# A change to a kernel

A Trainium2 kernel in raw Bass. Each change is traced through the code before it is run; then its result is given, and at the end why.

## The inputs

From the reference program:

~~~python
D_MODEL = 1024
BATCH = 1
SEQ = 512
DEPTH = 2
N_META = 16
BLOCK = 128
EPS = 1e-6
FOX_HEADS = 8
FOX_HEAD_DIM = 64
MLA_HEADS = 8
MLA_Q_RANK = 256
MLA_KV_RANK = 128
MLA_NOPE_DIM = 64
MLA_ROPE_DIM = 32
MLA_V_DIM = 64
ROPE_THETA = 10000.0
SWA_Q_HEADS = 8
SWA_KV_HEADS = 2
SWA_HEAD_DIM = 64
WINDOW = 128
N_BRANCH = 3
BRANCH_WIDTH = FOX_HEADS * FOX_HEAD_DIM
D_FF = 2816
CONV_WIDTH = 3
IN_SPLITS = (FOX_HEADS * FOX_HEAD_DIM, FOX_HEADS * FOX_HEAD_DIM, FOX_HEADS * FOX_HEAD_DIM, FOX_HEADS,
             MLA_Q_RANK, MLA_KV_RANK, MLA_ROPE_DIM,
             SWA_Q_HEADS * SWA_HEAD_DIM, SWA_KV_HEADS * SWA_HEAD_DIM, SWA_KV_HEADS * SWA_HEAD_DIM,
             N_BRANCH * D_MODEL)
IN_WIDTH = sum(IN_SPLITS)
kernel_name = 'hybrid_fox_mla_swa_convffn'
_drawn_inputs = setup_inputs
def setup_inputs(seed: int = 0) -> dict:
    key = jax.random.key(seed)
    ks = jax.random.split(key, 23)
    f32 = jnp.float32
    nrm = lambda k, shape, s: jax.random.normal(k, shape, f32) * s
    gain = lambda k, shape: 1.0 + 0.1 * jax.random.normal(k, shape, f32)
    return {
        'x': nrm(ks[0], (BATCH, SEQ, D_MODEL), 1.0),
        'meta_tokens': nrm(ks[1], (N_META, D_MODEL), 1.0),
        'norm1_g': gain(ks[2], (DEPTH, D_MODEL)),
        'w_in': nrm(ks[3], (DEPTH, D_MODEL, IN_WIDTH), D_MODEL ** -0.5),
        'fox_forget_b': 3.0 + 0.1 * jax.random.normal(ks[4], (DEPTH, FOX_HEADS), f32),
        'fox_q_g': gain(ks[5], (DEPTH, FOX_HEAD_DIM)),
        'fox_k_g': gain(ks[6], (DEPTH, FOX_HEAD_DIM)),
        'mla_q_a_g': gain(ks[7], (DEPTH, MLA_Q_RANK)),
        'mla_w_q_up': nrm(ks[8], (DEPTH, MLA_Q_RANK, MLA_HEADS * (MLA_NOPE_DIM + MLA_ROPE_DIM)), MLA_Q_RANK ** -0.5),
        'mla_kv_a_g': gain(ks[9], (DEPTH, MLA_KV_RANK)),
        'mla_w_kv_up': nrm(ks[10], (DEPTH, MLA_KV_RANK, MLA_HEADS * (MLA_NOPE_DIM + MLA_V_DIM)), MLA_KV_RANK ** -0.5),
        'mla_q_g': gain(ks[11], (DEPTH, MLA_NOPE_DIM + MLA_ROPE_DIM)),
        'mla_k_g': gain(ks[12], (DEPTH, MLA_NOPE_DIM + MLA_ROPE_DIM)),
        'swa_q_g': gain(ks[13], (DEPTH, SWA_HEAD_DIM)),
        'swa_k_g': gain(ks[14], (DEPTH, SWA_HEAD_DIM)),
        'swa_sinks': nrm(ks[15], (DEPTH, SWA_Q_HEADS), 0.5),
        'w_branch': nrm(ks[16], (DEPTH, N_BRANCH, BRANCH_WIDTH, D_MODEL), BRANCH_WIDTH ** -0.5),
        'w_o': nrm(ks[17], (DEPTH, D_MODEL, D_MODEL), D_MODEL ** -0.5),
        'norm2_g': gain(ks[18], (DEPTH, D_MODEL)),
        'ffn_w_up': nrm(ks[19], (DEPTH, D_MODEL, 2 * D_FF), D_MODEL ** -0.5),
        'ffn_conv_w': nrm(ks[20], (DEPTH, CONV_WIDTH, 2 * D_FF), CONV_WIDTH ** -0.5),
        'ffn_conv_b': nrm(ks[21], (DEPTH, 2 * D_FF), 0.02),
        'ffn_w_down': nrm(ks[22], (DEPTH, D_FF, D_MODEL), D_FF ** -0.5),
    }
def setup_inputs(seed=0):
    import zlib
    import numpy as np
    out = dict(_drawn_inputs(seed))
    spreads = {}
    factors = {'fox_forget_b': 31.056,
     'mla_q_a_g': 4.684,
     'mla_kv_a_g': 2.97,
     'mla_q_g': 4.521,
     'mla_k_g': 4.714,
     'swa_q_g': 2.956,
     'swa_k_g': 2.999,
     'swa_sinks': 26.602,
     'ffn_conv_b': 2.684,
     'fox_k_g': 3.095}
    for name, (base, spread) in spreads.items():
        noise = np.random.default_rng([zlib.crc32(name.encode()), seed]).standard_normal(out[name].shape)
        drawn = base * np.exp(spread * noise) if base else spread * noise
        out[name] = jnp.asarray(drawn.astype(out[name].dtype))
    for name, factor in factors.items():
        out[name] = (out[name] * factor).astype(out[name].dtype)
    return out
~~~

## The kernel

This version passes the check below. Parts that the changes do not touch are left out, as marked.

~~~python
import concourse.bass as bass
import numpy as np
from concourse import mybir
F32 = mybir.dt.float32
F32R = mybir.dt.float32r
ALU = mybir.AluOpType
ACT = mybir.ActivationFunctionType
P = 128
D = 1024
DEPTH = 2
SEQ = 512
META = 16
# ... lines 13 to 28 left out
JOBS = [(FOX, p) for p in range(PAIRS)] + [(SWA, p) for p in range(PAIRS)] + [(MLA, p) for p in range(PAIRS)]
# ... lines 30 to 52 left out
CC_ID = 0
CC_ONE = CC_ID + P
CC_PAIR = CC_ONE + P
CC_GF = CC_PAIR + P
CC_ZERO = CC_GF + GAINS
CC_FIRST = CC_ZERO + 1
CC_CS = CC_FIRST
CC_WIDE = CC_CS + T
CC_SWM = CC_WIDE + WIDE
CC_BAND = CC_SWM + SWM
CC_TRI = CC_BAND + 1
# ... lines 64 to 69 stand in the diff
G_STORED_IN_H = {4: 0, 5: 1, 6: 4, 7: 5}
Y_LAST = [4, 5, 6, 7, 0, 1, 2, 3]
STAT_LAG = 2
NORM_LAG = 4
RS_LEAD = 17
BEGIN = [65, 94, 122, 161, 192, 222, 250, 282, 319, 354, 384, 429]
ORDER = 'fk0 gF0 fv0 fq1 fk1 gF1 fk2 fq2 fv1 fk3 fv2 fq3 gF2 sq0 sk gF3 fv3 gF4 sq1 sq2 sv gF6 gF5 yF0 gF7 cq0 cq1 yF1 sq3 yF2 yF3 ckv yF4 yF6 mq0 yF5 mv0 mq1 yF7 gS0 mk0 gS2 mv1 mq2 gS1 gS3 mq3 yS0 mk1 yS1 mq4 gS4 mv2 mq5 yS2 gS5 mk2 gS6 mq6 yS3 gS7 mq7 yS4 yS7 yS5 mk3 gM0 mv3 gM6 gM4 yS6 gM1 gM5 gM7 gM2 gM3'
# ... lines 77 to 82 left out
ZEROS = 10
ZERO_AT = 17
FIRST_STAT = 1
FIRST_LEAD = 16
# ... lines 87 to 93 stand in the diff
    c[:, CC_ID:CC_ID + P] = np.eye(P)
    c[:, CC_ONE:CC_ONE + P] = 1.0
    c[:HD, CC_PAIR:CC_PAIR + HD] = 1.0
    c[HD:, CC_PAIR + HD:CC_PAIR + P] = 1.0
# ... lines 98 to 133 left out
        self.sem = nc.alloc_semaphore(name)
# ... lines 135 to 137 left out
    def tick(self, key, by=1):
        self.n += by
        self.marks[key] = self.n
        return by
    def at(self, *key):
        return self.known[key] if self.known else 1
class Tile:
    def __init__(self, kind, m, i):
        self.kind, self.m, self.i = kind, m, i
        self.nk = BLOCKS[kind]
        self.slot = i % 2
        self.freed = None
        self.joint = None
        self.n = None
        self.raw = None
def mixer_plan():
    tiles, order, start, end = [], [], {}, {}
    def tile(kind, m=0):
        t = Tile(kind, m, len(tiles))
        tiles.append(t)
# ... lines 158 to 166 left out
        kind, m = name.rstrip("0123456789"), int("0" + name.lstrip("abcdefghijklmnopqrstuvwxyzFSM"))
# ... lines 168 to 175 left out
    for s in range(2):
        mine = [t for t in tiles if t.slot == s]
        for before, after in zip(mine, mine[1:]):
            next_in_slot[before.i] = start[after.i]
    end_of = {(t.kind, t.m): end[t.i] for t in tiles}
# ... lines 181 to 183 left out
    def place(step):
        return step + ({"bank": None, "before": []},)
    raws = 0
    for t in tiles:
        if t.kind in NORMED:
            t.raw = raws % 3
            raws += 2 if t.kind == "mq" else 1
    normed = 0
    for t in tiles:
        e = end[t.i]
        put(e, 0, "done", t)
        if t.kind in NORMED:
            t.n = normed
            normed += 1
            if t.kind == "cq":
                if t.m == 0:
                    continue
                t.joint = tiles[t.i - 1]
            late = LATE.get(t.kind, 0)
# ... lines 203 to 209 stand in the diff
            job = t.m + job if job is not None else 2 * PAIRS + t.m // 2 if t.kind == "mq" else None
            if job is not None and job >= 2:
                at = max(at, BEGIN[job - 2] + ST_END)
            put(at, 6, "newton", t)
            put(at + 1, 6, "norm", t, 0)
            if t.kind in ("cq", "mk"):
                put(at + 2, 6, "norm", t, 1)
            if t.kind == "mq":
# ... lines 218 to 220 left out
            if t.kind == "mk" and t.m == 0:
                put(e - RS_LEAD, 4, *place(("RS", 0)))
                put(e - RS_LEAD + 1, 4, *place(("RS", 1)))
        if t.kind in ("fv", "sv", "mv"):
            late = LATE.get(t.kind, 0)
# ... lines 226 to 230 left out
        if t.kind == "ff":
            put(e + FIRST_STAT, -1, "layer stat", True)
            put(e - 6, -1, "layer stat", False)
            for step, at, rank in zip(("decay", "decay2", "extras", "extras2", "rope", "rope2"), START, (1, 7, 8, 4, 8, 8)):
                put(e + at, rank, step, 0)
            for n in range(ZEROS):
                put(ZERO_FIRST[n], 8, "zero", 0, n)
                put(ZERO_FIRST[-1] + 2 + 2 * n, 8, "zero", 1, n)
                put(ZERO_AT + ZERO_STEP * n, 8, "first zero", n)
# ... lines 240 to 246 left out
    for j, (br, p) in enumerate(JOBS):
        b = BEGIN[j]
        if br == MLA:
            if p < 2:
                put(b - M_LEAD - 9, 4, "ones", j)
# ... lines 252 to 279 left out
    plan = {"tiles": tiles, "order": order}
    for engine in ("pe", "dve", "act", "pool", "sp"):
# ... lines 282 to 284 left out
    turn, holder = 0, [None, None, None]
    for s in plan["pe"]:
        kind = s[0]
# ... lines 288 to 312 left out
        holder[turn] = takes
# ... lines 314 to 318 left out
        if t.kind in ("g", "y"):
# ... lines 320 to 334 left out
def build(nc, W, H, PRM, CST, POS, OUT, SCR, counts):
    plan = mixer_plan()
    tiles, order = plan["tiles"], plan["order"]
    LB = len(PLAN)
    at = [(nc.sbuf_base + 63) // 64 * 64]
# ... lines 340 to 381 left out
    at[0] = act_at
# ... lines 383 to 385 left out
    at[0] = mixer_end
    rawt = sb("rawt", [P, 3, T])
    sq_at = at[0]
    sq = sb("sq", [P, 2, T])
# ... lines 390 to 401 left out
    hsq = sq
# ... lines 403 to 406 left out
    cst = sb("cst", [P, CC_ALL])
    exact = sb("exact", [P, 2, P], F32R, offset=cst_at + 4 * CC_ONE)
# ... lines 409 to 416 left out
    unit = sb("unit", [P, 2])
    assert at[0] <= nc.sbuf_usable_end, (at[0], nc.sbuf_usable_end)
    ps = [nc.alloc_psum_tensor(f"ps{i}", [P, 1024], F32) for i in range(4)]
    banks = [ps[2][:, 0:512], ps[2][:, 512:1024], ps[3][:, 0:512]]
# ... lines 421 to 426 stand in the diff
    sq_lo = sqr[:, 1, :]
    cs = cst[:, CC_CS:CC_CS + T]
    CENTRE = 512 - TH
    SLOTS = (2, 3, 0, 1)
    DN_SLOTS = (2, 3, 0, 1, 0, 1, 2, 3)
    def full(slot):
        return ps[slot][:, CENTRE:CENTRE + T]
    def last_bank(m):
        return ps[SLOTS[m // 2]][:, m % 2 * 512:m % 2 * 512 + SEQ]
    def half(slot, j):
        return ps[slot][:, CENTRE + j * TH:CENTRE + (j + 1) * TH]
    signals = []
    def S(name):
        s = Signal(nc, name, counts)
        signals.append(s)
        return s
    s_first = nc.alloc_semaphore("first_constants_loaded")
# ... lines 444 to 453 left out
    residual_updated = S("residual_updated")
    residual_squared = S("residual_squared")
    sum_ready = S("sum_squares_ready")
    high_ready = S("high_part_ready")
    low_ready = S("low_part_ready")
# ... lines 459 to 466 stand in the diff
    layer_scale = S("layer_scale_ready")
    values_scaled = S("values_scaled")
    raw_taken = S("tile_scaled_down")
    query_turned = S("query_turned")
# ... lines 471 to 529 left out
    act_high = S("gated_high_part")
    act_low = S("gated_low_part")
    dve_step = S("dve_step")
    act_step = S("act_step")
    pool_step = S("pool_step")
# ... lines 535 to 540 stand in the diff
        if t.kind in NORMED:
            if t.kind == "cq" and t.m == 0:
                return copied, (t.i,)
            return (stat_copied if t.kind == "mq" else stat_taken), (t.i,)
        if t.kind in ("fv", "sv"):
# ... lines 546 to 552 left out
    for a, b in zip(tiles, tiles[2:]):
        previous[b.i] = a
    value_sets = ["fv0", "fv1", "fv2", "fv3", "sv0", "sv1", "mv0", "mv1", "mv2", "mv3"]
    def value_set(br, p):
        return value_sets.index({FOX: f"fv{p}", SWA: f"sv{p // 2}", MLA: f"mv{p}"}[br])
# ... lines 558 to 561 left out
    last_y = {t.m[0]: t.i for t in tiles if t.kind == "y"}
    stat_before, low_before, raw_before = {}, {}, {}
    prior, held, raws = None, {}, {}
    for t in tiles:
        if t.kind not in NORMED:
            continue
        places = [t.raw, (t.raw + 1) % 3] if t.kind == "mq" else [t.raw]
        raw_before[t.i] = [raws[i] for i in places if i in raws]
        for i in places:
            raws[i] = t.i
        if t.kind == "cq" and t.m == 0:
# ... lines 573 to 575 left out
        slots = (0, 1) if t.kind in ("cq", "mk") else (0,) if t.kind == "ckv" else (t.n % 2,)
# ... lines 577 to 602 left out
    def max_ranges(br, part):
        b = int(part[0])
        q = slice(META + (b - 1) * P, META + b * P)
        if part == "4a":
            return q, [(1, TH, 0)], cst[:, CC_WIDE:CC_WIDE + TH]
# ... lines 608 to 630 left out
    with block as blk:
        @blk.sync
        def _(sp):
# ... lines 634 to 647 left out
            sp.dma_start(cst[:, 0:CC_FIRST], CST[:, 0:CC_FIRST]).then_inc(s_first, 16)
            sp.dma_start(cst[:, CC_FIRST:CC_ALL], CST[:, CC_FIRST:CC_ALL]).then_inc(s_cst, 16)
# ... lines 650 to 652 left out
            for l in range(DEPTH):
# ... lines 654 to 677 left out
                last = len(JOBS) - 1
                sp.wait_ge(scores_ready.sem, scores_ready.at(l, last, 1, 4))
# ... lines 680 to 696 left out
        def _(pool):
            began = {"last": None}
            def settled():
                if began["last"]:
                    sem, n = began["last"]
# ... lines 702 to 717 left out
            def fill(t, lo, hi, i, e, c0, c1, value, by=1):
# ... lines 719 to 722 left out
                began["last"] = (pool_step.sem, pool_step.n)
# ... lines 724 to 733 left out
            began["last"] = (pool_step.sem, pool_step.n)
# ... lines 735 to 740 left out
            for l in range(DEPTH):
                n_blocks = 0
                for s in plan["pool"]:
# ... lines 744 to 762 left out
                    elif s[0] == "zero values":
# ... lines 764 to 768 left out
                        began["last"] = (pool_step.sem, pool_step.n)
# ... lines 770 to 772 left out
                        began["last"] = (pool_step.sem, pool_step.n)
# ... lines 774 to 792 left out
                    elif s[0] == "extras2":
# ... lines 794 to 800 left out
                        for e in range(2):
# ... lines 802 to 805 left out
                            began["last"] = (pool_step.sem, pool_step.n)
                            if br == SWA and p < 2:
# ... lines 808 to 810 left out
                                began["last"] = (pool_step.sem, pool_step.n)
# ... lines 812 to 819 left out
                    elif s[0] == "high":
                        t = s[1]
                        if t.kind in ("fq", "sq"):
                            j = FIRST_JOB[SWA if t.kind == "sq" else FOX] + t.m
                            i = j % 2
                            for e in range(2):
# ... lines 826 to 828 left out
                                nc.gpsimd.tensor_tensor(yq[own, i, e, :], q32[own, t.n % 2, :],
                                                        xq[own, i, e, :].bitcast(F32), ALU.subtract).then_inc(
                                    query_low.sem, query_low.tick((l, j, e)))
                                began["last"] = (query_low.sem, query_low.n)
                        elif t.kind == "fk":
                            j = t.m
                            i = j % 2
                            for e in range(2):
# ... lines 837 to 839 left out
                                nc.gpsimd.tensor_tensor(yk[other, i, e, 1:T + 1], q32[own, t.n % 2, :],
                                                        xk[own, i, e, 1:T + 1].bitcast(F32), ALU.subtract).then_inc(
                                    key_low.sem, key_low.tick((l, j, e)))
                                began["last"] = (key_low.sem, key_low.n)
                        elif t.kind == "sk":
                            pool.wait_ge(key_high.sem, key_high.at(l, "sk"))
                            settled()
                            nc.gpsimd.tensor_tensor(skl[:, :], q32[:, t.n % 2, :], skh[:, :].bitcast(F32),
                                                    ALU.subtract).then_inc(key_low.sem, key_low.tick((l, "sk")))
                            began["last"] = (key_low.sem, key_low.n)
                        elif t.kind == "cq":
                            for k in range(2):
                                pool.wait_ge(latent_high.sem, latent_high.at(l, "lat", k))
                                settled()
                                nc.gpsimd.tensor_tensor(latl[:, k, :], q32[:, k, :], lath[:, k, :].bitcast(F32),
                                                        ALU.subtract).then_inc(
                                    latent_ready.sem, latent_ready.tick((l, k)))
                                began["last"] = (latent_ready.sem, latent_ready.n)
                        elif t.kind == "ckv":
                            pool.wait_ge(latent_high.sem, latent_high.at(l, "lat", 2))
                            settled()
                            nc.gpsimd.tensor_tensor(latl[:, 2, :], q32[:, 0, :], lath[:, 2, :].bitcast(F32),
                                                    ALU.subtract).then_inc(
                                latent_ready.sem, latent_ready.tick((l, 2)))
                            began["last"] = (latent_ready.sem, latent_ready.n)
                        elif t.kind == "mq":
# ... lines 866 to 868 left out
                            nc.gpsimd.tensor_tensor(yq[0:MQ, j % 2, e, :], q32[0:MQ, t.n % 2, :],
                                                    xq[0:MQ, j % 2, e, :].bitcast(F32), ALU.subtract).then_inc(
                                query_low.sem, query_low.tick((l, j, e)))
                            began["last"] = (query_low.sem, query_low.n)
                        elif t.kind == "mk":
                            j = FIRST_JOB[MLA] + t.m
                            for e in range(2):
                                pool.wait_ge(key_high.sem, key_high.at(l, j, e))
                                settled()
                                nc.gpsimd.tensor_tensor(yk[0:MQ, j % 2, e, 1:T + 1], q32[0:MQ, e, :],
                                                        xk[0:MQ, j % 2, e, 1:T + 1].bitcast(F32),
                                                        ALU.subtract).then_inc(
                                    key_low.sem, key_low.tick((l, j, e)))
                                began["last"] = (key_low.sem, key_low.n)
                    elif s[0] == "head copy":
# ... lines 884 to 886 left out
                        nc.gpsimd.tensor_tensor(otl[:, ot_at(j), :], oraw[:, :], oth[:, ot_at(j), :].bitcast(F32),
                                                ALU.subtract).then_inc(heads_low.sem, heads_low.tick((l, j)))
                        began["last"] = (heads_low.sem, heads_low.n)
# ... lines 890 to 892 left out
        def _(act):
# ... lines 894 to 903 left out
            def guess_root(n, bias):
                follows(nc.scalar.activation(square[:, :], ssum[:, :], ACT.Ln, scale=1.0 / n, bias=bias))
                follows(nc.scalar.activation(rstd[:, :], square[:, :], ACT.Exp, scale=-0.5))
                return nc.scalar.activation(square[:, :], rstd[:, :], ACT.Square)
            def rsqrt_guess(key, slot, n):
                act.wait_ge(stat_ready.sem, stat_ready.at(*key))
                copy(ssum[:, :], full(slot)).then_inc(stat_copied.sem, stat_copied.tick(key))
# ... lines 911 to 919 left out
            for k in range(KD):
# ... lines 921 to 923 left out
                nc.scalar.activation(merged[:, k, :], h[:, k, :], ACT.Square).then_inc(
                    residual_squared.sem, residual_squared.tick((-1, "dn", k)))
            for l in range(DEPTH):
                for s in plan["act"]:
                    if s[0] == "layer stat":
                        if s[1] != (l == 0):
                            continue
                        logarithms()
                        act.wait_ge(ready_made.sem, ready_made.at())
                        rsqrt_guess((l, "n1"), 2, D).then_inc(guess_ready.sem, guess_ready.tick((l, "n1")))
                    elif s[0] == "done":
# ... lines 935 to 954 stand in the diff
                                act.wait_ge(heads_low.sem, heads_low.at(l - 1, len(JOBS) - 1))
                            copy(oraw[0:HEADS, :], full(t.slot)[0:HEADS, :]).then_inc(
                                logit_taken.sem, logit_taken.tick((l,)))
                            copy(krt[HD:P, :], full(t.slot)[HD:P, :]).then_inc(
                                rope_copied.sem, rope_copied.tick((l,)))
                        elif t.kind == "mv":
# ... lines 961 to 964 left out
                            copy(vt[:, 1:T + 1], full(t.slot)).then_inc(
                                values_copied.sem, values_copied.tick((l, t.kind, t.m)))
                    elif s[0] == "stat":
# ... lines 968 to 970 left out
                        if stat_before[t.i] is not None:
# ... lines 972 to 974 left out
                        if t.kind == "mq":
                            ins = rsqrt_guess((l, t.i), t.slot, n)
                        else:
                            act.wait_ge(stat_taken.sem, stat_taken.at(l, t.i))
                            ins = guess_root(n, epsb[:, 0:1] if t.kind == "mk" else 0.0)
# ... lines 980 to 1006 left out
                    elif s[0] == "high":
                        t = s[1]
                        here = q32[:, t.n % 2, :]
                        j = {"fq": 0, "fk": 0, "sq": PAIRS, "mk": 2 * PAIRS}.get(t.kind, -1)
                        j = FIRST_JOB[MLA] + t.m // 2 if t.kind == "mq" else t.m + j if j >= 0 else None
                        if j is not None:
# ... lines 1013 to 1018 left out
                        if t.kind in ("fq", "sq", "fk"):
# ... lines 1020 to 1032 left out
                        elif t.kind == "sk":
                            act.wait_ge(raw_taken.sem, raw_taken.at(l, t.i))
                            copy(skh[:, :], here).then_inc(key_high.sem, key_high.tick((l, "sk")))
                        elif t.kind == "cq":
                            for k in range(2):
                                act.wait_ge(raw_taken.sem, raw_taken.at(l, t.joint.i if k == 0 else t.i))
# ... lines 1039 to 1054 left out
                    elif s[0] == "kfill":
# ... lines 1056 to 1059 left out
                        act.wait_ge(key_low.sem, key_low.at(l, "sk"))
# ... lines 1061 to 1071 left out
                    elif s[0] == "rope":
                        act.wait_ge(rope_scaled.sem, rope_scaled.at(l))
                        nc.scalar.activation(krr[ROPE:HD, :], krt[HD:MQ, :], ACT.Square).then_inc(
# ... lines 1075 to 1081 left out
                    elif s[0] in ("VT", "VE"):
                        t, second, place = s[1], s[2], s[3]
                        n = value_sets.index(f"{t.kind}{t.m}") + second
                        last = s[0] == "VE"
# ... lines 1086 to 1134 left out
                    elif s[0] == "ST":
# ... lines 1136 to 1140 left out
                        before = pt_before(j, e, t)
                        if before is not None:
                            act.wait_ge(product_done.sem, product_done.at(l, *before))
# ... lines 1144 to 1171 left out
                def square_residual(which, k):
# ... lines 1173 to 1175 left out
                    nc.scalar.activation(hsq[:, k % 2, :], h[:, k, :], ACT.Square).then_inc(
# ... lines 1177 to 1211 left out
        def _(pe):
# ... lines 1213 to 1218 left out
            def gemm(n, slot, x_hi, x_lo, first, last, skip=0):
                a_hi, a_lo = weights(n)
                parts = [(half(slot, 0)[:, skip:TH], slice(skip, TH)), (half(slot, 1), slice(TH, T))]
                for j, (out, sl) in enumerate(parts):
                    a = nc.tensor.matmul(out, a_hi, x_hi[:, sl], start=first, stop=False)
# ... lines 1224 to 1226 left out
                for out, sl in parts:
                    ins = nc.tensor.matmul(out, a_lo, x_hi[:, sl], start=False, stop=last)
                return ins
            def gemm_in_bank(n, out, x_hi, x_lo, first, last):
                a_hi, a_lo = weights(n)
                a = nc.tensor.matmul(out, a_hi, x_hi, start=first, stop=False)
# ... lines 1233 to 1235 left out
                return nc.tensor.matmul(out, a_lo, x_hi, start=False, stop=last)
            def stat(slot, rhs, lhs, first=True, last=True):
                for j in range(2):
                    ins = nc.tensor.matmul(half(slot, j), lhs, rhs[:, j * TH:(j + 1) * TH], start=first, stop=last)
                return ins
            def bank_free(l, place):
                for name, key in place["before"]:
                    pe.wait_ge(by_name[name].sem, by_name[name].at(l, *key))
            for l in range(DEPTH):
# ... lines 1245 to 1248 left out
                for s in plan["pe"]:
                    if s[0] == "block":
# ... lines 1251 to 1258 left out
                        if t.kind == "mq":
                            pe.wait_ge(latent_ready.sem, latent_ready.at(l, k))
                            x_hi, x_lo = lath[:, k, :], latl[:, k, :]
                        elif t.kind in ("mk", "mv"):
                            pe.wait_ge(latent_ready.sem, latent_ready.at(l, 2))
                            x_hi, x_lo = lath[:, 2, :], latl[:, 2, :]
                        elif t.kind == "y":
                            j = FIRST_JOB[t.m[0]] + k
                            if j not in seen:
                                pe.wait_ge(heads_low.sem, heads_low.at(l, j))
                                seen.add(j)
# ... lines 1270 to 1272 left out
                        ins = gemm(l * LB + n_blocks, t.slot, x_hi, x_lo, k == 0, k == t.nk - 1,
                                   two_before if t.kind in ("g", "y") else 0)
                        n_blocks += 1
                        if k == t.nk - 1:
                            ins.then_inc(tile_ready.sem, tile_ready.tick((l, t.i)))
                    elif s[0] == "layer stat":
                        if s[1] != (l == 0):
# ... lines 1280 to 1296 stand in the diff
                            stat_ready.marks[(l, "sq", t.n - 1)] = stat_ready.n
                    elif s[0] == "RS":
                        j, place = s[1], s[2]
                        pe.wait_ge(rope_squared.sem, rope_squared.at(l))
                        bank_free(l, place)
                        nc.tensor.matmul(banks[place["bank"]][:, 0:TH], ones[ROPE:HD, :],
# ... lines 1303 to 1323 left out
                    elif s[0] in ("M", "MM"):
# ... lines 1325 to 1330 left out
                        if s[0] == "MM":
                            for e in range(2):
                                rows = rows_of(br, e)[0]
                                ins = nc.tensor.matmul(bank[0:META, 32 * e:32 * e + META], xq[rows, i, e, 0:META],
                                                       xk[rows, i, e, 1:1 + META], start=True, stop=True)
                            ins.then_inc(scores_made.sem, scores_made.tick((l, j, 1, "0")))
                        else:
                            e, part = s[2], s[3]
                            rows = rows_of(br, e)[0]
# ... lines 1340 to 1352 left out
                            for k0, nk, col in ranges:
                                ins = nc.tensor.matmul(bank[:, col:col + nk], xq[rows, i, e, q],
                                                       xk[rows, i, e, k0:k0 + nk], start=True, stop=True)
# ... lines 1356 to 1365 left out
                    elif s[0] in ("STM", "ST"):
# ... lines 1367 to 1382 left out
                        for e in range(2) if s[0] == "STM" else (s[2],):
# ... lines 1384 to 1390 left out
                            rows = rows_of(br, e)[1]
# ... lines 1392 to 1454 left out
                for m in range(2, KD):
                    slot = SLOTS[m % 4]
# ... lines 1457 to 1465 left out
                for t in range(2 * FT):
                    slot = SLOTS[t % 4]
# ... lines 1468 to 1480 left out
                    if t == 0:
                        pe.wait_ge(sum_ready.sem, sum_ready.at(l, "wo", KD - 1))
                        pe.wait_ge(residual_updated.sem, residual_updated.at(l, "wo", KD - 1))
                        stat(1, hsum[:, :], ones).then_inc(stat_ready.sem, stat_ready.tick((l, "n2")))
                for m in range(KD):
                    slot = DN_SLOTS[m]
# ... lines 1487 to 1500 left out
                    else:
                        before = max(i for i in range(m) if DN_SLOTS[i] == slot)
                        pe.wait_ge(residual_updated.sem, residual_updated.at(l, "dn", before))
# ... lines 1504 to 1511 left out
        def _(dve):
# ... lines 1513 to 1526 left out
            def newton(l, name, n, has_eps=False, out=rstd):
# ... lines 1528 to 1530 left out
                else:
                    ins = nc.vector.scalar_tensor_tensor(out=square[:, :], in0=ssum[:, :], scalar=n * EPS,
                                                         in1=square[:, :], op0=ALU.add, op1=ALU.mult)
                step(ins, l, "newton", name)
                nc.vector.scalar_tensor_tensor(out=out[:, :], in0=square[:, :], scalar=-3.0 * n, in1=rstd[:, :],
                                               op0=ALU.add, op1=ALU.mult).then_inc(
                    normed.sem, normed.tick((l, name)))
                dve.wait_ge(normed.sem, normed.at(l, name))
            def low_input(l, k):
                dve.wait_ge(high_ready.sem, high_ready.at(l, "n1", k))
                nc.vector.scalar_tensor_tensor(out=xl[:, k, :], in0=h[:, k, :], scalar=prm[:, l, PC_N1 + k:PC_N1 + k + 1],
                                               in1=xh[:, k, :].bitcast(F32), op0=ALU.mult, op1=ALU.subtract).then_inc(
                    low_ready.sem, low_ready.tick((l, "n1", k)))
            def low_of_merged(l, d):
                dve.wait_ge(merged_high.sem, merged_high.at(l, d))
                nc.vector.tensor_tensor(ml[:, d, :], merged[:, d, :], mh[:, d, :].bitcast(F32),
                                        ALU.subtract).then_inc(merged_low.sem, merged_low.tick((l, d)))
            def sum_square(l, which, k):
# ... lines 1549 to 1553 left out
                else:
                    dve.wait_ge(sum_ready.sem, sum_ready.at(l, which, k - 1))
                    nc.vector.tensor_tensor(hsum[:, :], hsum[:, :], squares, ALU.add).then_inc(
                        sum_ready.sem, sum_ready.tick((l, which, k)))
            def low_parts_taken(l, t):
                for b, i in low_before[t.i]:
                    if b.kind in ("fq", "sq"):
                        j = FIRST_JOB[SWA if b.kind == "sq" else FOX] + b.m
# ... lines 1562 to 1566 left out
                    elif b.kind == "sk":
                        dve.wait_ge(key_low.sem, key_low.at(l, "sk"))
                    elif b.kind in ("cq", "ckv"):
                        dve.wait_ge(latent_ready.sem, latent_ready.at(l, 2 if b.kind == "ckv" else i))
                    elif b.kind == "mq":
                        dve.wait_ge(query_low.sem, query_low.at(l, FIRST_JOB[MLA] + b.m // 2, b.m % 2))
                    else:
                        dve.wait_ge(key_low.sem, key_low.at(l, FIRST_JOB[MLA] + b.m, i))
            nc.vector.memset(epsb[:, :], EPS)
# ... lines 1576 to 1584 stand in the diff
                if k == 0:
                    high_part(0)
                    dve.wait_ge(s_hi, 1)
                    nc.vector.tensor_tensor(wl[0][:, :], raw[:, 0, :], wh[0][:, :].bitcast(F32), ALU.subtract).then_inc(
                        s_lo, 1)
# ... lines 1590 to 1595 left out
            for k in range(KD - 4, KD):
                sum_square(-1, "dn", k)
            dve.wait_ge(s_first, 16)
            for l in range(DEPTH):
                nc.vector.tensor_tensor(gain[:, l, :], prm[:, l, 0:GAINS], cst[:, CC_GF:CC_GF + GAINS], ALU.mult)
# ... lines 1601 to 1606 stand in the diff
                    if s[0] == "block":
                        advance(l, n_blocks)
                        n_blocks += 1
                    elif s[0] == "layer stat":
                        if s[1] != (l == 0):
                            continue
                        newton(l, "n1", D, out=lrstd)
                        nc.vector.tensor_scalar(teps[:, :], ssum[:, :], EPS / D, EPS * EPS, ALU.mult, ALU.add).then_inc(
                            layer_scale.sem, layer_scale.tick((l,)))
                        dve.wait_ge(layer_scale.sem, layer_scale.at(l))
# ... lines 1617 to 1631 stand in the diff
                        dve.wait_ge(squared.sem, squared.at(l, t.i))
                        nc.vector.tensor_tensor(sq_lo[rows, :], sq[rows, 1, :], sq_hi[rows, :].bitcast(F32),
                                                ALU.subtract).then_inc(
                            squares_split.sem, squares_split.tick((l, t.i)))
                    elif s[0] == "stat":
                        t = s[1]
                        if t.kind == "mk":
                            dve.wait_ge(stat_ready.sem, stat_ready.at(l, t.i))
                            dve.wait_ge(rope_summed.sem, rope_summed.at(l, 1))
                            dve.wait_ge(raw_taken.sem, raw_taken.at(l, stat_before[t.i]))
                            nc.vector.tensor_tensor(ssum[:, :], full(t.slot), rope_sum, ALU.add).then_inc(
                                stat_taken.sem, stat_taken.tick((l, t.i)))
                        elif t.kind != "mq":
                            dve.wait_ge(stat_ready.sem, stat_ready.at(l, t.i))
                            if stat_before[t.i] is not None:
                                dve.wait_ge(raw_taken.sem, raw_taken.at(l, stat_before[t.i]))
                            nc.vector.scalar_tensor_tensor(
                                out=ssum[:, :], in0=teps[:, :], scalar=float(MEAN_OF[t.kind]), in1=full(t.slot),
                                op0=ALU.mult, op1=ALU.add).then_inc(stat_taken.sem, stat_taken.tick((l, t.i)))
                    elif s[0] == "done":
                        t = s[1]
                        src = full(t.slot)
                        if t.kind in ("fv", "sv"):
# ... lines 1655 to 1662 left out
                        elif t.kind == "g":
# ... lines 1664 to 1666 left out
                            elif t.m[0] != FOX:
                                before = gate_before(t.m)
                                if before is None:
                                    dve.wait_ge(key_filled.sem, key_filled.at(l, FIRST_JOB[SWA] + 3))
                                else:
                                    dve.wait_ge(gate_used.sem, gate_used.at(l, "sum", *before))
# ... lines 1673 to 1675 left out
                        elif t.kind == "mq":
                            dve.wait_ge(tile_ready.sem, tile_ready.at(l, t.i))
                            main, turned = rawt[:, t.raw, :], rawt[:, (t.raw + 1) % 3, :]
                            for before in raw_before[t.i]:
                                dve.wait_ge(raw_taken.sem, raw_taken.at(l, before))
                            nc.vector.tensor_tensor(turned[HD:MQ, :], src[MQ:P, :], gq[MQ:P, :], ALU.mult)
                            dve.wait_ge(squared.sem, squared.at(l, t.i))
                            nc.vector.tensor_tensor(main[0:MQ, :], src[0:MQ, :], gq[0:MQ, :], ALU.mult).then_inc(
                                query_turned.sem, query_turned.tick((l, t.i)))
                        elif t.kind == "y":
# ... lines 1686 to 1689 left out
                            nc.vector.scalar_tensor_tensor(out=gate, in0=gate, scalar=1.0, in1=src, op0=ALU.add,
# ... lines 1691 to 1693 left out
                            if br != FOX:
                                nc.vector.tensor_tensor(merged[:, d, :], merged[:, d, :], gate, ALU.add).then_inc(
# ... lines 1696 to 1708 left out
                    elif s[0] == "decay2":
# ... lines 1710 to 1718 left out
                        nc.vector.tensor_tensor(nd[0:HEADS, 1, :], nld, nd[0:HEADS, 0, :].bitcast(F32),
                                                ALU.subtract).then_inc(decay_ready.sem, decay_ready.tick((l,)))
                    elif s[0] == "turn":
# ... lines 1722 to 1724 left out
                        nc.vector.tensor_tensor(main[HD:MQ, :], main[HD:MQ, :], turned[HD:MQ, :], ALU.add).then_inc(
# ... lines 1726 to 1762 left out
                    elif s[0] == "rope":
                        gk, first = gsb[:, 2, :], gsb[:, 3, :]
# ... lines 1765 to 1771 left out
                    elif s[0] == "rope2":
                        gk, first = gsb[:, 2, :], gsb[:, 3, :]
# ... lines 1774 to 1779 left out
                    elif s[0] in ("M", "MM"):
# ... lines 1781 to 1795 left out
                        else:
# ... lines 1797 to 1812 left out
                            nc.vector.tensor_tensor_reduce(sc, sc, mask, -1.0, start, ALU.add, ALU.min, dst).then_inc(
                                max_taken.sem, max_taken.tick((l, j, e, part)))
                    elif s[0] == "STM":
# ... lines 1816 to 1822 left out
                        nc.vector.tensor_tensor(sc, sc, mask, ALU.add).then_inc(
                            meta_masked.sem, meta_masked.tick((l, j)))
                    elif s[0] == "ST":
# ... lines 1826 to 1835 left out
                        nc.vector.tensor_tensor(sc, sc, cst[0:nk, a:a + n], ALU.add).then_inc(
# ... lines 1837 to 1851 left out
                def residual(which, k, slot, scalar):
                    dve.wait_ge(tile_ready.sem, tile_ready.at(l, which, k))
                    nc.vector.scalar_tensor_tensor(out=h[:, k, :], in0=full(slot), scalar=scalar, in1=h[:, k, :],
                                                   op0=ALU.mult, op1=ALU.add).then_inc(
# ... lines 1856 to 1861 left out
                for m in range(KD):
# ... lines 1863 to 1867 left out
                    nc.vector.scalar_tensor_tensor(out=xl[:, m, :], in0=h[:, m, :],
                                                   scalar=gain[:, l, PC_N2 + m:PC_N2 + m + 1],
                                                   in1=xh[:, m, :].bitcast(F32), op0=ALU.mult, op1=ALU.subtract).then_inc(
# ... lines 1871 to 1873 left out
                for f in range(FT):
                    for side, dst in ((0, cg), (1, cv)):
# ... lines 1876 to 1890 left out
                        nc.vector.scalar_tensor_tensor(
                            out=dst[:, skip + 2:T], in0=src[:, skip:T - 2], scalar=prm[:, l, cw:cw + 1],
                            in1=dst[:, skip + 2:T], op0=ALU.mult, op1=ALU.add).then_inc(
# ... lines 1894 to 1900 left out
                    nc.vector.tensor_tensor(al[:, f, skip:T], cv[:, f % 2, skip:T], ah[:, f, skip:T].bitcast(F32),
                                            ALU.subtract).then_inc(act_low.sem, act_low.tick((l, f)))
                for m in range(KD):
                    advance_by(FT)
                    if l + 1 == DEPTH:
                        dve.wait_ge(tile_ready.sem, tile_ready.at(l, "dn", m))
                        nc.vector.tensor_tensor(h[:, m, META:T], last_bank(m), h[:, m, META:T], ALU.add).then_inc(
# ... lines 1908 to 1920 left out
        at = {"fq": O_FQ, "fk": O_FK, "fv": O_FV, "cq": O_CQ, "ckv": O_CKV, "sq": O_SQ, "sk": O_SK, "sv": O_SV}
# ... lines 1922 to 2011 left out
~~~

## The check

Each version is built for the chip and then run in the instruction-level simulator with its race detector on. The run must end, and the outputs must be finite and agree with the reference within bounds. A version can fail by a data race, a semaphore race, a deadlock, NaN or inf, wrong values, a read of memory that it has not written, or a refusal by the build. The simulator fills memory that was never written with NaN and refuses most reads of bytes that still belong to an earlier tile.

## Change 1, to the kernel above

~~~diff
--- before.py
+++ after.py
@@ -64,6 +64,7 @@
 CC_T0 = CC_BAND + 2 * P
 CC_ALL = CC_T0 + SEQ
 MEAN_OF = {"fq": HD, "fk": HD, "sq": HD, "sk": HD, "cq": 2 * P, "ckv": P, "mq": MQ, "mk": MQ}
+SPLIT_SQUARES = ('mk', 'sq')
 NORMED = ("fq", "fk", "sq", "sk", "cq", "ckv", "mq", "mk")
 BLOCKS = {"ff": KD, "fq": KD, "fk": KD, "fv": KD, "cq": KD, "ckv": KD, "sq": KD, "sk": KD, "sv": KD,
           "mq": 2, "mk": 1, "mv": 1, "g": KD, "y": PAIRS}
@@ -87,7 +88,7 @@
 FIRST_STEP = 0.8
 START = [12, 16, 4, 18, 21, 26, 11]
 LAG = {('dve', 'layer stat'): 1, ('dve', 'M'): 1, ('dve', 'MM'): 1, ('act', 'O'): -1, ('pool', 'high'): 2, ('act', 'head copy'): 1, ('act', 'tanh'): -1, ('dve', 'rope2'): 1, ('dve', 'decay'): 1, ('dve', 'rope'): 2, ('act', 'inverse'): 4, ('dve', 'heads'): 2, ('act', 'VT'): -1, ('dve', 'join'): 1, ('dve', 'VT'): 1, ('pe', 'MM'): 1, ('dve', 'turn'): 1}
-LATE = {'sk': 2, 'cq': 2, 'fv': 1}
+LATE = {'sk': 2, 'cq': 2, 'fv': 1, 'sq': 1}
 def constants():
     c = np.zeros((P, CC_ALL), np.float32)
     i = np.arange(P)[:, None]
@@ -203,7 +204,7 @@
             put(min(e + STAT_LAG + late, next_in_slot[t.i] - 1), 3, "stat", t)
             if t.joint:
                 put(e + 1, 3, "join", t)
-            else:
+            if t.kind in SPLIT_SQUARES:
                 put(e + 1, 3, "split", t)
             at = e + NORM_LAG + late
             job = {"fq": 0, "fk": 0, "sq": PAIRS, "mk": 2 * PAIRS}.get(t.kind)
@@ -421,6 +422,7 @@
     heads_out = ps[3][:, 512:1024]
     ident = cst[:, CC_ID:CC_ID + P]
     ones = exact[:, 0, :].bitcast(F32)
+    pair = exact[:, 1, :].bitcast(F32)
     ones_r = exact[:, 0, :]
     pair_r = exact[:, 1, :]
     sq_hi = sqr[:, 0, :]
@@ -459,8 +461,8 @@
     copied = S("tile_copied")
     squared = S("tile_squared")
     squares_joined = S("latent_squares_joined")
-    squares_rounded = S("latent_squares_rounded")
     squares_split = S("squares_split")
+    ones_rounded = S("ones_rounded")
     stat_ready = S("statistic_ready")
     guess_ready = S("rsqrt_guess_ready")
     stat_copied = S("statistic_copied")
@@ -535,6 +537,13 @@
     by_name = {"stat_copied": stat_copied, "values_ended": values_ended, "max_taken": max_taken, "shift_placed": shift_placed, "values_placed": values_placed,
                "meta_probs_ready": meta_probs_ready, "probs_ready": probs_ready,
                "meta_heads_copied": meta_heads_copied, "rope_summed": rope_summed}
+    square_before, holder = {}, [None, None]
+    for t in tiles:
+        if t.kind in NORMED:
+            places = (0, 1) if t.kind in SPLIT_SQUARES else (t.n % 2,)
+            square_before[t.i] = sorted({holder[p] for p in places if holder[p] is not None})
+            for p in places:
+                holder[p] = t.n
     def frees(t):
         if t.kind == "ff":
             return rope_copied, ()
@@ -935,20 +944,18 @@
                         t = s[1]
                         if t.kind in NORMED:
                             act.wait_ge(tile_ready.sem, tile_ready.at(l, t.i))
-                            if t.n >= 1 and not t.joint:
-                                act.wait_ge(stat_ready.sem, stat_ready.at(l, "sq", t.n - 1))
+                            for before in square_before[t.i]:
+                                act.wait_ge(stat_ready.sem, stat_ready.at(l, "sq", before))
                             rows = slice(0, MQ) if t.kind == "mq" else slice(0, P)
+                            if t.kind in SPLIT_SQUARES:
+                                nc.scalar.activation(sq_hi[rows, :], full(t.slot)[rows, :], ACT.Square)
+                            place = 1 if t.kind in SPLIT_SQUARES else t.n % 2
+                            nc.scalar.activation(sq[rows, place, :], full(t.slot)[rows, :],
+                                                 ACT.Square).then_inc(squared.sem, squared.tick((l, t.i)))
                             if t.kind != "mq":
                                 for before in raw_before[t.i]:
                                     act.wait_ge(raw_taken.sem, raw_taken.at(l, before))
                                 copy(rawt[:, t.raw, :], full(t.slot)).then_inc(copied.sem, copied.tick((l, t.i)))
-                            if t.kind == "cq":
-                                nc.scalar.activation(sq[:, 1 - t.m, :], full(t.slot),
-                                                     ACT.Square).then_inc(squared.sem, squared.tick((l, t.i)))
-                            else:
-                                nc.scalar.activation(sq_hi[rows, :], full(t.slot)[rows, :], ACT.Square)
-                                nc.scalar.activation(sq[rows, 1, :], full(t.slot)[rows, :],
-                                                     ACT.Square).then_inc(squared.sem, squared.tick((l, t.i)))
                         elif t.kind == "ff":
                             act.wait_ge(tile_ready.sem, tile_ready.at(l, t.i))
                             if l > 0:
@@ -1280,17 +1287,30 @@
                             continue
                         if l == 0:
                             pe.wait_ge(s_first, 16)
+                            pe.wait_ge(ones_rounded.sem, ones_rounded.at(0))
                         pe.wait_ge(sum_ready.sem, sum_ready.at(l - 1, "dn", KD - 1))
                         stat(2, hsum[:, :], ones).then_inc(stat_ready.sem, stat_ready.tick((l, "n1")))
                     elif s[0] == "stat":
                         t = s[1]
-                        pe.wait_ge(squares_split.sem, squares_split.at(l, t.i))
                         rows = slice(0, MQ) if t.kind == "mq" else slice(0, P)
+                        single = t.kind in ("cq", "mq", "ckv")
+                        if t.kind in SPLIT_SQUARES:
+                            pe.wait_ge(squares_split.sem, squares_split.at(l, t.i))
+                        else:
+                            pe.wait_ge(squared.sem, squared.at(l, t.i))
+                        if t.kind == "cq":
+                            pe.wait_ge(squares_joined.sem, squares_joined.at(l))
                         if t.kind == "mq":
                             pe.wait_ge(query_turned.sem, query_turned.at(l, t.i))
-                        lhs = ones_r if t.kind in ("cq", "mq", "ckv") else pair_r
-                        stat(t.slot, sq_hi[rows, :], lhs[rows, :], last=False)
-                        ins = stat(t.slot, sq_lo[rows, :], lhs[rows, :], first=False)
+                        else:
+                            pe.wait_ge(copied.sem, copied.at(l, t.i))
+                        if t.kind in SPLIT_SQUARES:
+                            lhs = ones_r if single else pair_r
+                            stat(t.slot, sq_hi[rows, :], lhs[rows, :], last=False)
+                            ins = stat(t.slot, sq_lo[rows, :], lhs[rows, :], first=False)
+                        else:
+                            lhs = ones if single else pair
+                            ins = stat(t.slot, sq[rows, t.n % 2, :], lhs[rows, :])
                         ins.then_inc(stat_ready.sem, stat_ready.tick((l, t.i)))
                         stat_ready.marks[(l, "sq", t.n)] = stat_ready.n
                         if t.kind == "cq":
@@ -1576,9 +1596,6 @@
             nc.vector.memset(nmx[:, :, :], 0.0)
             nc.vector.memset(nm0[:, :], 0.0)
             nc.vector.memset(ptm[:, :, :], 0.0)
-            dve.wait_ge(s_first, 16)
-            nc.vector.tensor_copy(ones_r, cst[:, CC_ONE:CC_ONE + P])
-            nc.vector.tensor_copy(pair_r, cst[:, CC_PAIR:CC_PAIR + P])
             dve.wait_ge(s_prm, 16)
             for k in range(KD):
                 low_input(0, k)
@@ -1601,6 +1618,10 @@
                 ins = nc.vector.tensor_scalar(nsink[:, l, :], prm[:, l, PC_SINK:PC_SINK + HEADS], -1.0, None, ALU.mult)
             ins.then_inc(ready_made.sem, ready_made.tick(()))
             dve.wait_ge(ready_made.sem, ready_made.at())
+            dve.wait_ge(s_first, 16)
+            nc.vector.tensor_copy(ones_r, cst[:, CC_ONE:CC_ONE + P])
+            nc.vector.tensor_copy(pair_r, cst[:, CC_PAIR:CC_PAIR + P]).then_inc(
+                ones_rounded.sem, ones_rounded.tick((0,)))
             for l in range(DEPTH):
                 n_blocks = 0
                 for s in plan["dve"]:
@@ -1617,15 +1638,8 @@
                     elif s[0] == "join":
                         t = s[1]
                         dve.wait_ge(squared.sem, squared.at(l, t.i))
-                        nc.vector.tensor_tensor(sq[:, 1, :], sq[:, 0, :], sq[:, 1, :], ALU.add).then_inc(
+                        nc.vector.tensor_tensor(sq[:, t.n % 2, :], sq[:, 0, :], sq[:, 1, :], ALU.add).then_inc(
                             squares_joined.sem, squares_joined.tick((l,)))
-                        dve.wait_ge(squares_joined.sem, squares_joined.at(l))
-                        nc.vector.tensor_copy(sq_hi[:, :], sq[:, 1, :]).then_inc(
-                            squares_rounded.sem, squares_rounded.tick((l,)))
-                        dve.wait_ge(squares_rounded.sem, squares_rounded.at(l))
-                        nc.vector.tensor_tensor(sq_lo[:, :], sq[:, 1, :], sq_hi[:, :].bitcast(F32),
-                                                ALU.subtract).then_inc(
-                            squares_split.sem, squares_split.tick((l, t.i)))
                     elif s[0] == "split":
                         t = s[1]
                         rows = slice(0, MQ) if t.kind == "mq" else slice(0, P)
~~~

### Trace

1. The diff, hunk by hunk.
 - `SPLIT_SQUARES = ('mk', 'sq')` is added.
 - `LATE` gains `'sq': 1`, which moves the sq stat steps and the norm step of sq3.
 - The plan puts "split" only for mk and sq; cq1 keeps "join".
 - `pair` is the F32 view of `exact[:, 1, :]`.
 - `squares_rounded` goes and `ones_rounded` arrives.
 - `square_before` is a per-place table over the two halves of `sq`.
 - ACT "done" now squares first and copies to `rawt` second. Other kinds use `sq[:, t.n % 2]`.
 - PE stat takes new waits and has an fp32 path.
 - The DVE copies into `ones_r` and `pair_r` move behind `ready_made`.
 - DVE join writes `sq[:, t.n % 2]`, and its rounding and subtraction are removed.

2. Numbering of the normed tiles. The opening lines of the plan are left out, so the absolute base is unseen. Taking one fq ahead of fk0, the numbers are fk0 1, fq1 2, fk1 3, fk2 4, fq2 5, fk3 6, fq3 7, sq0 8, sk 9, sq1 10, sq2 11, cq0 12, cq1 13, sq3 14, ckv 15, mq0 16, mq1 17, mk0 18, and mk3 last. Another base changes parity only; cq0 and cq1 remain adjacent and so take different places.

3. Is a place of `sq` overwritten before PE has read it?
 - Tile 0 takes place 0 and tile 1 takes place 1, both with empty lists. Tile 2 waits for 0, tile 3 for 1.
 - sq0 (8) takes both places and waits for 6 and 7.
 - sk (9) waits for 8 and takes place 1. sq1 (10) has holders 8 and 9 and waits for both.
 - sq2 (11) waits for 10. cq0 (12) and cq1 (13) each wait for 11.
 - sq3 (14) waits for 12 and 13.
 - The last tile, mk3, covers both places.
 Each wait is `stat_ready.at(l, "sq", before)`, incremented by the last matmul of the reader. The Trainium skill's TensorE page says matmuls complete in program order, so one increment covers both halves. The writes are ordered.

4. Does cq1 wait for a statistic that needs cq1 itself? Key `(l, "sq", 12)` is marked only by the cq1 statistic, through `stat_ready.marks[(l, "sq", t.n - 1)]`. The list for cq1 holds 11 alone, since place 1 was last held by sq2. No cycle arises, and sq3 finds marks for both 12 and 13.

5. The join. DVE waits for `squared` of cq1, which follows cq0's square on the same ACT queue. It reads both places and writes place `t.n % 2` in place, element for element. PE waits `squares_joined.at(l)`, whose key `(l,)` matches `tick((l,))`, then reads `sq[rows, t.n % 2, :]` of the same tile t. Place and order agree. The removed block carried two waits on its own results, and both results are gone with it.

6. The first tiles of layer 1. Could their squares overwrite `hsq`, which is `sq`, while DVE still sums residual squares? PE runs the layer-1 "layer stat" six steps before the end of ff and waits there for `sum_ready.at(l - 1, "dn", KD - 1)`. The `tile_ready` of both first normed tiles comes later on PE, and ACT waits for it. Tile 1 may now pass tile 0's statistic, yet it still has this older order. In layer 0 the residual squares lie in `merged`.

7. The changed order on ACT. The statistic of a tile overwrites its own slot: `stat(t.slot, ...)`. With the copy now last, `squared` no longer implies that `rawt` has been filled. PE therefore waits `copied.at(l, t.i)` for every kind but mq, and `copied` is ticked for exactly those kinds. For mq, DVE reads the slot and PE waits `query_turned` as well as `squared`. cq0's slot is freed by `copied`, now behind its square, so both ACT reads are finished.

8. Bank conflicts in mq. DVE reads partitions 96 to 127 while ACT squares 0 to 95. The PSUM page of the Trainium skill allows different quadrants of one bank at once. DVE waits for `squared` before reading `src[0:MQ]`. This part stands as it was.

9. Could the raw wait between square and copy deadlock? ACT waits `raw_taken` of earlier holders of the rawt place, at the same program position as before. Squares become available sooner, while PE's need for the copy existed before through `squared`. No new edge points backwards.

10. The split tiles. ACT writes `sq_hi` (place 0) and `sq[..., 1]`; DVE waits `squared` and subtracts into `sq_lo`. The alias line is left out, but the in-place pattern fits the two-place reservation. PE waits `squares_split` only for mk and sq, the only kinds that tick it. sk, fq, fk, cq, ckv and mq wait for no missing key.

11. The constants. `exact` lies over `cst` at CC_ONE, so the DVE copies rewrite bytes the DMA brought. DVE waits `s_first` 16 first. Formerly `sum_ready` of the start-up sums implied the copies; now those sums precede them. PE at l == 0 waits `ones_rounded.at(0)`, key `(0,)`, ticked by the second, in-order copy. The layer-0 "layer stat" sits at the end of ff plus 1, before the first normed stat and before RS, so all printed reads follow. DVE reaches the copies without waiting on PE in any printed line. Whether a left-out Pool or ACT line reads those ones after `ready_made` cannot be seen.

12. Operands. The new matmul has fp32 `pair` or `ones`, fp32 `sq`, and at most one TH-wide half per bank. `ones` was already used in this form by the layer statistic. For mq both sides span partitions 0 to 95. `pair` and `ones` hold 0 and 1 exactly, and `sq` is unrounded fp32, so the sums are no less precise.

13. The later sq steps. With 8 blocks a tile, sq0 ends near step 128: split 129, stat 131, norm no earlier than 133, against job start 192. sk ends near 136, after sq0's stat. sq3 ends near 240 and its job begins at 282. The stat is still capped by `next_in_slot[t.i] - 1`. DVE's stat of the next tile needs the previous `raw_taken`; a later sq stat only eases that, and the next normed end lies 8 steps away. No inversion appears.

14. Semaphore count: one out, one in. The names `place`, `single` and `holder` hide nothing printed.

15. Weighing. The riskiest new access is the PE statistic overwriting a slot that ACT still has to copy into `rawt`; `pe.wait_ge(copied.sem, copied.at(l, t.i))` closes it. The in-place rewrite of the ones is next, closed for PE by `ones_rounded`. What remains is an unseen reader of those bytes. The forecast is that the version passes.

Verdict before the run: it passes the check (chance of passing: 87 in 100).

### Result

The version passed the check.

## Why change 1 passed

A near version failed with a data race:

~~~text
PsumBankConflict: PSUM bank conflict (core 0): PE WRITE(ps1) and the earlier Activation READ(ps1) both use PSUM bank 2, partitions 0-31, and nothing orders them: the earlier instruction is Activation instruction #25 and engine PE is only synchronized with Activation instructions through #24.
Prior Instruction I-3105 : ACT Activation out=[dt.float32@rawt_82_set:[[1584, 128], [1, 528]]] in=[dt.float32@ps1_set+248:[[1024, 128], [1, 528]], 0, 1, 0] func=ActivationFunctionType.Copy  update:S[tile_copied]++1
[cut]
~~~

From that version to this one:

~~~diff
--- before.py
+++ after.py
@@ -1303,4 +1303,6 @@
                         if t.kind == "mq":
                             pe.wait_ge(query_turned.sem, query_turned.at(l, t.i))
+                        else:
+                            pe.wait_ge(copied.sem, copied.at(l, t.i))
                         if t.kind in SPLIT_SQUARES:
                             lhs = ones_r if single else pair_r
~~~

The statistic of a normed tile is written into the PSUM slot that holds the tile itself: `stat(t.slot, ...)`. ACT must finish its reads of that slot first, the square (two squares for mk and sq) and the copy into `rawt`.

The change puts the copy after the square. `squared` therefore no longer covers the copy, and neither does `squares_split`, which follows from `squared`. What keeps it right is `pe.wait_ge(copied.sem, copied.at(l, t.i))`. `copied` is incremented by the copy itself, for every kind except mq. An mq tile has no such copy, and PE waits for `query_turned` there.

The near version lacks exactly that `else` branch. Its message names PE WRITE(ps1) against the ACT read I-3105, a Copy from `ps1` at +248 (CENTRE) into `rawt` that updates `tile_copied`, in bank 2. PE was synchronized through ACT instruction #24 and the copy is #25. The square is likely #24. The message does not say which tile it was.

In the kernel before the change the copy stood ahead of the squares, so a wait that followed `squared` covered both. The rule is in the message: nothing ordered the two accesses to one bank. The Trainium skill's PSUM page says such an overlap raises an error on trn2 and can corrupt the read.

The trace in hindsight. The forecast was right, by the right cause. Step 7 decided it: it saw that `squared` no longer implies the copy and named the wait that the near version lacks.

Three details are false. Step 5 says of the removed waits "both results are gone with it". Only the rounding and the subtraction went; the join still increments `squares_joined`, and PE waits for it. Step 9 puts the raw wait "at the same program position as before"; it stood before both square and copy and now stands between them. Step 13 says of the next tile's wait for `raw_taken` that "a later sq stat only eases that". It eases only the sq tile's own wait; `LATE` also moves the norm of sq3 one step later, which leaves the next tile's stat one step less. For sq0 the norm is planned at 136 and the stat of sk near 140. None of the three changes the verdict.

Step 2's base, step 10's alias of `sq_hi` and step 11's other readers of the ones rested on left-out lines. The pass settles them for the simulator only.

To carry over. When two reads of one PSUM slot are reordered on an engine, check which of them carries the semaphore that the slot's next writer waits for. If that one is now first, the writer needs a wait that covers the later read too, as one on that read's own increment does.
